# A change to a kernel

A Trainium2 kernel in Tile. Each change is traced through the code before it is run; then its result is given, and at the end why.

## The inputs

From the reference program:

~~~python
D_MODEL = 1024
BATCH = 1
SEQ = 512
DEPTH = 1
DEC_BATCH = 1
DEC_SEQ = 512
PAST_LEN = 128
GRID_W = 64
P_DIM = 256
GLA_HEADS = 4
GLA_DK = 64
GLA_DV = 128
GLA_GATE_RANK = 16
GLA_TAU = 16.0
GLA_CHUNK = 64
ATTN_HEADS = 8
ATTN_KV_HEADS = 2
ATTN_DH = 64
Q_BLOCK = 128
ROPE_THETA = 10000.0
D_FF = 2816
LN_EPS = 1e-5
QK_EPS = 1e-6
GN_EPS = 1e-5
DEEPNORM_ALPHA = (2.0 * DEPTH) ** 0.25
DEEPNORM_BETA = (8.0 * DEPTH) ** -0.25
GLA_QK_W = GLA_HEADS * GLA_DK
GLA_V_W = GLA_HEADS * GLA_DV
ATTN_Q_W = ATTN_HEADS * ATTN_DH
ATTN_KV_W = ATTN_KV_HEADS * ATTN_DH
IN_SPLITS = (GLA_QK_W, GLA_QK_W, GLA_V_W, GLA_V_W, GLA_GATE_RANK, GLA_GATE_RANK, ATTN_Q_W, ATTN_KV_W, ATTN_KV_W)
D_IN = sum(IN_SPLITS)
MIX_W = GLA_V_W + ATTN_Q_W
kernel_name = "hymba_gla_axialrope_gqa_macaron_deepnorm_encoder"
_first_inputs = setup_inputs
_narrow_inputs = setup_inputs
~~~

The reference program's inputs, by name, type and shape:

~~~text
x_prompt: float32 [1, 512, 1024]
x_sample: float32 [1, 512, 1024]
p_prompt: float32 [1, 1, 512, 256]
p_sample: float32 [1, 1, 512, 256]
ffn1_wg: float32 [1, 1024, 2816]
ffn1_wu: float32 [1, 1024, 2816]
ffn1_wd: float32 [1, 2816, 1024]
ln1_g: float32 [1, 1024]
ln1_b: float32 [1, 1024]
w_in: float32 [1, 1024, 2336]
gla_w2f: float32 [1, 16, 256]
gla_b2f: float32 [1, 256]
gla_w2b: float32 [1, 16, 256]
gla_b2b: float32 [1, 256]
gla_gn_g: float32 [1, 128]
q_norm_g: float32 [1, 64]
k_norm_g: float32 [1, 64]
w_out: float32 [1, 1024, 1024]
ln2_g: float32 [1, 1024]
ln2_b: float32 [1, 1024]
ffn2_wg: float32 [1, 1024, 2816]
ffn2_wu: float32 [1, 1024, 2816]
ffn2_wd: float32 [1, 2816, 1024]
ln3_g: float32 [1, 1024]
ln3_b: float32 [1, 1024]
w_pg: float32 [1, 1024, 1024]
b_pg: float32 [1, 1024]
w_pe: float32 [1, 256, 1024]
~~~

## The kernel

This version passes the check below. Parts that the changes do not touch are left out, as marked.

~~~python
from contextlib import ExitStack
import numpy as np
import concourse.bass as bass
import concourse.tile as tile
from concourse import mybir
F32 = mybir.dt.float32
F32R = mybir.dt.float32r
U32 = mybir.dt.uint32
I32 = mybir.dt.int32
AF = mybir.ActivationFunctionType
ALU = mybir.AluOpType
AX = mybir.AxisListType
ALPHA = 2.0 ** 0.25
LN_EPS = 1e-5
QK_EPS = 1e-6
GN_EPS = 1e-5
NT = 4
NKT = 8
PASSES = [(kt, 0, b) for kt in range(NKT) for b in range(2)] + [(kt, 1, 0) for kt in range(NKT)]
NFT = 22
FC = 2
HEADS = 8
GH = 4
PLAN = dict(s0=102,
# ... lines 25 to 28 left out
            A=(157, 159, 160),
# ... lines 30 to 32 left out
NP = NFT // 2
NQ = 2 * NP
LEAD = 2
ORDER = (0, 1, 4, 5, 6, 3, 2)
GROUPS = ((0, 1, 4), (5, 6, 7), (8, 9, 10))
TAIL = (2, 3)
PARTS = ((0, 0), (0, 1), (1, 0))
LOW_UP = (1, 5, 2)
LOW_DOWN = ORDER
def up_order():
    two = lambda p, k: [(2 * p, k), (2 * p + 1, k)]
    out = []
    for p in range(LEAD):
        out += two(p, 0) + two(p, 1)
    for p in range(NP):
        more = LEAD <= p + 1 < NP
        out += two(p, 4) + two(p, 5) + (two(p + 1, 0) if more else []) + two(p, 6)
        out += (two(p + 1, 1) if more else []) + two(p, 3) + two(p, 2)
    return out
class Layer:
    def __init__(self, tc, ctx, d, outs):
        self.tc, self.nc, self.d, self.outs = tc, tc.nc, d, outs
        P = lambda name, bufs, **k: ctx.enter_context(tc.tile_pool(name=name, bufs=bufs, **k))
# ... lines 56 to 59 left out
        self.rp = P("raw", 3)
        self.rx, self.turn = None, 0
        self.sp = P("small", 4)
        self.pm = P("pm", 4, space=bass.MemoryType.PSUM)
        self.pd = P("pd", 4, space=bass.MemoryType.PSUM)
        self.X = {}
        self.Y = {}
        self.table = None
        self.queue, self.raws, self.ready = [], [], []
        self.todo, self.W, self.D, self.XB, self.st = [], {}, {}, [], {}
    def const(self, name, shape, dt=F32):
        t = self.cp.tile(list(shape), dt, name="c_" + name)
        self.nc.sync.dma_start(t, self.d[name])
        return t
    def consts(self, hp):
        nc = self.nc
        C = lambda n, shape, dt=F32: self.cp.tile(list(shape), dt, name="c_" + n)
        def tmp(n, shape):
            t = hp.tile([128, 2, 512], F32R, tag="h", name=n).bitcast(F32).rearrange("p a n -> p (a n)")
            t = t[:, :int(np.prod(shape[1:]))]
            return t.rearrange("p (a b c) -> p a b c", a=4, b=2) if len(shape) == 4 else \
                t.rearrange("p (a b) -> p a b", a=4) if len(shape) == 3 else t
        self.U = self.const("U", (128, 2, 132))
        self.mask = self.const("mask", (128, 2, 128), U32)
        self.gn = self.const("gn", (128, 1))
        self.lnT = self.const("lnT", (128, 48))
        mx = self.const("mx", (128, 2))
        rope = tmp("rope", (128, 4, 2, 64))
        nc.sync.dma_start(rope, self.d["rope"])
        qkg = tmp("qkg", (128, 4, 64))
        nc.sync.dma_start(qkg, self.d["qkg"].partition_broadcast(128))
        self.rope = C("ropeg", (128, 2, 2, 4, 64))
        for i, f in ((0, 0.125), (1, 1.0)):
            for j in range(2):
                g = qkg[:, 2 * i + j].unsqueeze(1).to_broadcast([128, 4, 64])
                nc.vector.scalar_tensor_tensor(self.rope[:, i, j], rope[:, :, j], f, g, ALU.mult, ALU.mult)
        w2 = tmp("w2raw", (128, 512))
        nc.sync.dma_start(w2, self.d["w2"])
        self.w2 = C("w2", (128, 512), F32R)
        nc.scalar.activation(self.w2, w2, AF.Copy)
        u = tmp("w2l", (128, 512))
        nc.vector.tensor_scalar(u, self.w2.bitcast(F32), mx[:, 1:2], None, op0=ALU.mult)
        nc.vector.scalar_tensor_tensor(self.w2, w2, mx[:, 0:1], u, ALU.mult, ALU.add)
    def small(self, n, tag):
        return self.sp.tile([128, n], F32, tag=tag, name=tag)
    def bank_m(self):
        return self.pm.tile([128, 512], F32, tag="pm", name="pm")
    def bank_d(self):
        return self.pd.tile([128, 512], F32, tag="pd", name="pd")
    def split(self, raw, hi, lo, eng=None):
        nc = self.nc
        first = nc.scalar.activation(hi, raw, AF.Copy)
        (eng or nc.vector).tensor_tensor(lo, raw, hi.bitcast(F32), ALU.subtract)
        return first.ins
    def plan(self, srcs):
        self.queue += [src.rearrange("p a n -> p (a n)") if len(src.shape) == 3 else src for src in srcs]
    def raw(self, src):
        self.turn ^= 1
        pool = self.rx if self.rx is not None and self.turn else self.rp
        r = pool.tile([128, 1024], F32, tag="raw", name="raw")
        n = src.shape[1]
        self.nc.sync.dma_start(r[:, :n], src)
        return r[:, :n]
    def piece(self, src, place=None, eng=None):
        w = place() if place else self.wp.tile([128, 2, 512], F32R, tag="w", name="w")
        n = src.shape[1]
        hi = self.split(src, w[:, 0, :n], w[:, 1, :n], eng or self.nc.gpsimd)
        if not place:
            self.last = hi
        return w
    def prefetch(self):
        while len(self.ready) < 4 and (self.raws or self.queue):
            r = self.raws.pop(0) if self.raws else self.raw(self.queue.pop(0))
            n = r.shape[1] // 2
            self.ready += [self.piece(r[:, :n]), self.piece(r[:, n:])]
        while len(self.raws) < 2 and self.queue:
            self.raws.append(self.raw(self.queue.pop(0)))
    def next_w(self):
        self.prefetch()
        return self.ready.pop(0)
    def expln(self, out, in_, func, **k):
        if self.table is None:
            return self.nc.scalar.activation(out, in_, func, **k)
        with self.tc.issue_after(self.table):
            self.lastx = self.nc.scalar.activation(out, in_, func, **k)
            return self.lastx
    def rsqrt(self, v, n, tag):
        nc = self.nc
        t = self.small(n, tag + "a")
        y = self.small(n, tag + "y")
        self.expln(t, v, AF.Ln)
        self.expln(y, t, AF.Exp, scale=-0.5)
        a = self.small(n, tag + "a")
        nc.vector.scalar_tensor_tensor(a, v, -0.5, y, ALU.mult, ALU.mult)
        nc.vector.tensor_tensor(a, a, y, ALU.mult)
        nc.vector.scalar_tensor_tensor(y, a, 1.5, y, ALU.add, ALU.mult)
        return y
# ... lines 157 to 171 left out
    def x_tiles(self, x3, have=()):
        X = dict(have)
        if not X:
            X["raw"] = self.rest()
        for k in (0, 1, 3):
            if k not in X:
                X[k] = self.xp.tile([128, 4, 2, 512], F32R, tag="x", name=f"X{k}")
        for k in (4, 5, 6):
            X[k] = x3.tile([128, 4, 2, 512], F32R, tag=f"x{k}", name=f"X{k}")
        return X
    def rest(self):
        return self.xp.tile([128, 8, 512], F32, tag="x", name="rest")
    def last_x(self, X, src):
        X[2] = self.xp.tile([128, 4, 2, 512], F32R, tag="x", name="X2")
        for k in range(4):
            self.split(src(k), X[2][:, k, 0], X[2][:, k, 1])
    def load_x(self, X):
        nc = self.nc
        sub = lambda o, x, y: nc.vector.tensor_tensor(o, x, y, ALU.subtract)
        raw = {}
        def get(s, k):
            if s == 0:
                raw[0, k] = self.yp.tile([128, 2, 512], F32, tag="y", name="rawx")
            else:
                raw[1, k] = X["raw"][:, 2 * k:2 * k + 2]
            if (s, k) == (0, 0):
                for a in range(2):
                    nc.sync.dma_start(raw[0, 0][:, a], self.d["xT"][s, :, a])
            else:
                nc.sync.dma_start(raw[s, k], self.d["xT"][s, :, 2 * k:2 * k + 2])
        def put(src, i, c):
            t = X[i][:, 2 * c:2 * c + 2]
            self.split(src, t[:, :, 0], t[:, :, 1])
        def s1(c):
            sub(raw[0, c], raw[0, c], raw[1, c])
            nc.vector.tensor_tensor(raw[1, c], raw[1, c], raw[1, 2 + c], ALU.add)
            put(raw[1, c], 4, c)
        def s2(c):
            sub(raw[1, c], raw[1, 2 + c], raw[0, c])
            put(raw[1, c], 5, c)
        def s4():
            for c in range(2):
                sub(raw[0, 2 + c], raw[0, 2 + c], raw[1, c])
            self.last_x(X, lambda k: raw[0, 2 + k // 2][:, k % 2])
        return dict(get=get, first=lambda k: put(raw[0, k], k // 2, k % 2), s1=s1, s2=s2,
                    s3=lambda c: put(raw[0, c], 6, c), a22=lambda c: put(raw[1, 2 + c], 3, c), s4=s4)
    def w_ops(self, b11, b12, b21, b22, place=None):
        def op(i, src, *pre):
            def f(sums=None, low=None):
                for o, x, y in pre:
                    (sums or self.nc.gpsimd).tensor_tensor(o(), x(), y(), ALU.subtract)
                return self.piece(src(), place, low)
            return i, f
        return dict([op(0, b11), op(1, b21), op(4, b11, (b11, b12, b11)), op(5, b11, (b11, b22, b11)),
                     op(6, b12, (b12, b22, b12)), op(3, b21, (b21, b21, b11)), op(2, b22)])
    def need(self, keys, ahead):
        while self.todo and (any(k not in self.W for k in keys) or len(self.W) < ahead):
            key, f = self.todo.pop(0)
            if key is None:
                f()
            else:
                self.W[key] = f()
    def up_work(self, i, X):
        R, ops = {}, {}
        def load(q, e):
            def f():
                R[q, e] = self.raw(self.d[f"wgu{i}"][2 * (q // 2) + e, q % 2].rearrange("p k f -> p (k f)"))
            return None, f
        for q in range(NQ):
            get = lambda e, h, q=q: (lambda: R[q, e][:, 512 * h:512 * h + 512])
            ops[q] = self.w_ops(get(0, 0), get(1, 0), get(0, 1), get(1, 1))
        v = self.nc.vector
        def op(q, k):
            first = i == 1 and (q < 2 or (q < 4 and k < 2))
            return ("up", q, k), lambda: ops[q][k](v if first else None, v if first or k in LOW_UP else None)
        out = []
        if i == 1:
            x = self.load_x(X)
            do = lambda n, *a: (None, lambda: x[n](*a))
            out += [load(0, 0), do("get", 0, 0), load(1, 0), do("get", 0, 1), op(0, 0), do("first", 0), do("first", 1),
                    op(1, 0), do("get", 0, 2), do("get", 0, 3), load(2, 0), load(3, 0), op(0, 1),
                    do("first", 2), do("first", 3), op(1, 1), do("get", 1, 0), do("get", 1, 2), do("get", 1, 1),
                    do("get", 1, 3), load(0, 1), load(1, 1), op(2, 0), op(3, 0), do("s1", 0), op(2, 1), op(3, 1),
                    do("s1", 1), op(0, 4), op(1, 4), do("s2", 0), do("s2", 1), op(0, 5), op(1, 5),
# ... lines 256 to 269 left out
        R, ops, loads = {}, {}, []
# ... lines 271 to 274 left out
        def load(p, e):
            def f():
                if p in TAIL:
                    R[p, e] = spare(e)
                    self.nc.sync.dma_start(R[p, e], src(p, e))
                else:
                    R[p, e] = self.raw(src(p, e))
            return None, f
        low = lambda k: self.nc.vector if k in LOW_DOWN else None
        def op(p, k):
            return ("down", p, k), lambda: ops[p][k](None, low(k))
        def op_tail(p, k):
            def f():
                with self.tc.issue_after(self.last):
                    self.D[p, k] = ops[p][k](None, low(k))
            return None, f
# ... lines 291 to 305 left out
    def up(self, i, X, hs, early):
        nc = self.nc
        A, B, C, U, SG = {}, {}, {}, {}, {}
        add = lambda o, x, y: nc.vector.tensor_tensor(o, x, y, ALU.add)
        def half(n, q):
            if (n, q // 2) not in U:
                U[n, q // 2] = self.yp.tile([128, 2, 512], F32, tag="y", name="u")
            return U[n, q // 2][:, q % 2]
        def use(q, k, src, put=None):
            p, j = divmod(q, 2)
            if (p, k // 2) not in SG:
                SG[p, k // 2] = self.yp.tile([128, 2, 512], F32, tag="y", name="sg")
# ... lines 318 to 367 left out
    def h_ops(self, p, k, SG, hs):
# ... lines 369 to 371 left out
        def out(dst, src):
            n = src.shape[1]
            h = self.yp.tile([128, 2, 512], F32R, tag="y", name="hs")[:, :, :n]
            self.split(src, h[:, 0], h[:, 1])
            nc.sync.dma_start(dst, h.bitcast(F32))
# ... lines 377 to 414 left out
    def big(self):
        self.XB.append(self.xp.tile([128, 4, 2, 512], F32R, tag="x", name="XB"))
        return self.XB[-1]
    def h_load(self, hs, n):
        g, k = divmod(n, 7)
        t = self.XB[n % 4] if n >= 4 else self.big()
        self.nc.sync.dma_start(t[:, 0:3].bitcast(F32), hs[g, ORDER[k]])
    def h_tail(self, hs, s):
        H = {}
        A, B = self.XB[1 - s if s == 0 else 2], self.XB[0 if s == 0 else 3]
        places = [A[:, 0], A[:, 1], A[:, 2], B[:, 0], B[:, 1], B[:, 2],
                  self.XB[1][:, 3] if s == 0 else self.wp.tile([128, 2, 512], F32R, tag="w", name="w")]
        for k, t in zip(ORDER, places):
            H[k] = t.rearrange("p a n -> p (a n)").rearrange("p (g h n) -> p g h n", g=2, h=2)
            self.nc.sync.dma_start(H[k].bitcast(F32), hs["t", s, k])
        return H
    def stat(self, s, t, dd):
        if s not in self.st:
            self.st[s] = self.sp.tile([128, NT, 2, 6], F32, tag="bn", name="bn", bufs=2)
        self.nc.vector.bn_stats(self.st[s][:, t, dd], self.Y[s, t][:, dd * 512:(dd + 1) * 512])
    def down(self, hs, rows, residual, ln):
        nc = self.nc
        GOES = {0: (0, 0), 1: (0, 0), 5: (0, 1), 4: (1, 1), 6: (1, 1), 3: (1, 0), 2: (0, 1)}
        touched, banks = set(), {}
        residual = list(residual)
        def evac(s, t, dd, bank):
            if (s, t) not in self.Y:
                self.Y[s, t] = self.yp.tile([128, 1024], F32, tag="y", name=f"Y{s}{t}")
            yv = self.Y[s, t][:, dd * 512:(dd + 1) * 512]
            if (s, t, dd) in touched:
                nc.vector.tensor_tensor(yv, yv, bank, ALU.add)
            else:
                touched.add((s, t, dd))
                if rows:
                    nc.vector.tensor_tensor(yv, bank, rows[1][:, dd * 512:(dd + 1) * 512], ALU.add)
                else:
                    nc.scalar.activation(yv, bank, AF.Copy)
# ... lines 452 to 469 left out
        for n in range(21):
# ... lines 471 to 476 left out
            D = [self.W.pop(x) for x in keys]
            H = [self.XB[n % 4][:, j] for j in range(3)]
# ... lines 479 to 484 left out
        HT = [self.h_tail(hs, s) for s in range(2)]
        self.rx = None
        first = ln(0)
        for s in range(2):
            banks.clear()
            for k in ORDER:
                H = [HT[s][k][:, g] for g in range(2)]
# ... lines 492 to 498 left out
    def spills(self, i):
        D = self.tc.dram_tile
        hs = {(g, k): D([128, 3, 2, 512], F32, name=f"hs{i}_{g}_{k}") for g in range(3) for k in range(7)}
        hs.update({("t", s, k): D([128, 2, 2, 256], F32, name=f"hs{i}_t{s}_{k}") for s in range(2) for k in range(7)})
        return hs
    def ffn(self, i, ysrc, ln, have=(), mid=None, rows=None):
        P = lambda name, bufs: self.tc.tile_pool(name=f"{name}{i}", bufs=bufs, reuse_waits="tile")
        hs = self.spills(i)
        self.D, self.XB, self.st = {}, [], {}
        tail_places = []
        def place():
            if not tail_places:
                tail_places.extend(["h"] * 11 + ["x2", "x3", "w"])
            x = tail_places.pop(0)
            pool = self.hp if x == "h" else self.wp
            return self.XB[int(x[1])][:, 3] if x[0] == "x" else pool.tile([128, 2, 512], F32R, tag=x, name="dt")
        def spare(e):
            return self.hp.tile([128, 1024], F32, tag="h", name="dr")
        with P("x3", 1) as x3:
            X = self.XO = self.x_tiles(x3, have)
            self.todo = self.up_work(i, X) + self.down_work(i, place, spare)
            yield from self.up(i, X, hs, {1: lambda: [self.h_load(hs, n) for n in range(2)]})
        with P("hp", 13) as hp:
            self.hp = hp
            self.Y = {}
            for n in (2, 3):
                self.h_load(hs, n)
            if mid:
                mid(hp)
            g = rows(hp) if rows else None
            rt = [hp.tile([128, 1024], F32, tag="h", name="r") for _ in range(2)]
            def fetch(s, t):
                self.nc.sync.dma_start(rt[t % 2], ysrc(s, t))
            def res(s, t):
                y, r = self.Y[s, t], rt[t % 2]
                if g:
                    self.nc.vector.tensor_tensor(r, r, g[0], ALU.mult)
                self.nc.vector.scalar_tensor_tensor(y, r, 2.0 * ALPHA, y, ALU.mult, ALU.add)
            todo = []
            for n in range(2 * NT):
                todo += [(2 * n + (6 if n > 1 else 3), lambda a=divmod(n, NT): fetch(*a)), (2 * n + 9, lambda a=divmod(n, NT): res(*a))]
            todo.sort(key=lambda x: x[0])
            yield from self.down(hs, g, todo, ln)
    def row(self, i, j, t):
        src = self.d["lnw"][2 * (i - 1) + j:2 * (i - 1) + j + 1, :]
        self.nc.sync.dma_start(t, src.partition_broadcast(128).rearrange("p a n -> p (a n)"))
        return t
    def ln_scale(self, s, eps, fast=False):
        nc = self.nc
        mv = self.sp.tile([128, 2, NT], F32, tag="mv", name="mv", bufs=2)
        for t in range(NT):
            nc.vector.bn_aggr(mv[:, :, t], self.st[s][:, t])
        del self.st[s]
        v = self.small(NT, "lnv")
        nc.vector.tensor_scalar_add(v, mv[:, 1], eps)
        return mv[:, 0], (self.rsqrt if fast else self.rsqrt_dve)(v, NT, "ln")
    def ln_z(self, s, t, m, r):
        y = self.Y[s, t]
        self.nc.vector.tensor_scalar(y, y, m[:, t:t + 1], r[:, t:t + 1], op0=ALU.subtract, op1=ALU.mult)
    def affine(self, z, g, b):
        self.nc.vector.tensor_tensor(z, z, g, ALU.mult)
        self.nc.vector.tensor_tensor(z, z, b, ALU.add)
    def turn_k(self, s, i, k):
        nc = self.nc
        p = self.bank_d()
        for t in range(NT):
            nc.tensor.transpose(p[:, t * 128:(t + 1) * 128], self.Y[s, t][:, k * 128:(k + 1) * 128], self.ident)
        c = 16 * (i - 1) + k
        nc.scalar.activation(p, p, AF.Identity, scale=self.lnT[:, c:c + 1], bias=self.lnT[:, c + 8:c + 9])
        return p
    def flip(self, s, i, name, raw=None):
        nc = self.nc
        self.X[s] = [self.xp.tile([128, 4, 2, 512], F32R, tag="x", name=f"{name}{s}{j}") for j in range(2)]
        for k in range(8):
            p = self.turn_k(s, i, k)
            x = self.X[s][k // 4][:, k % 4]
            nc.scalar.activation(x[:, 0], p, AF.Copy)
            nc.vector.tensor_tensor(x[:, 1], p, x[:, 0].bitcast(F32), ALU.subtract)
            if raw is not None:
                nc.scalar.activation(raw[:, k], p, AF.Copy)
            yield
    def flip_second(self, s, i):
# ... lines 581 to 583 left out
        for k in range(4):
            p21 = self.turn_k(s, i, k)
            p22 = self.turn_k(s, i, k + 4)
            def put(j, src):
                x = X[j][:, k]
                nc.scalar.activation(x[:, 0], src, AF.Copy)
                nc.vector.tensor_tensor(x[:, 1], src, x[:, 0].bitcast(F32), ALU.subtract)
            a11, a12 = X["raw"][:, k], X["raw"][:, 4 + k]
            if k % 2 == 0:
                r = self.yp.tile([128, 2, 512], F32, tag="y", name="r22")
# ... lines 594 to 606 left out
    def tok_group(self, s, nq, width, kt0, evac):
        nc = self.nc
        banks = [self.bank_m() for _ in range(NT)]
        for q in range(nq):
            w = [self.next_w()[:, :, :width] for _ in range(2)]
            for t in range(NT):
                for a in range(2):
                    kt = kt0 + 2 * q + a
                    x = self.X[s][kt // 4][:, kt % 4]
                    for m, (i, j) in enumerate(((0, 0), (0, 1), (1, 0))):
                        nc.tensor.matmul(banks[t][:, :width], x[:, i, t * 128:(t + 1) * 128], w[a][:, j],
                                         start=(q == 0 and a == 0 and m == 0),
                                         stop=(q == nq - 1 and a == 1 and m == 2))
                    if q == nq - 1 and a == 1:
                        evac(t, banks[t])
                    yield
class Middle:
    def __init__(self, L, ctx, h1):
        self.L, self.tc, self.nc, self.d = L, L.tc, L.nc, L.d
        tc = self.tc
        P = lambda name, bufs: ctx.enter_context(tc.tile_pool(name=name, bufs=bufs, reuse_waits="tile"))
# ... lines 628 to 631 left out
        nc = self.nc
        self.spill = {}
        for s in range(2):
            for n in ("gv", "G", "l"):
                self.spill[n, s] = [tc.dram_tile([128, 512], F32, name=f"sp_{n}{s}{t}") for t in range(NT)]
            self.spill["gqk", s] = [tc.dram_tile([128, 512], F32, name=f"sp_gqk{s}{t}") for t in range(4)]
            self.spill["h1", s] = h1[s]
        self.op = P("o", 4)
        self.mix, self.Q, self.K = {}, {}, {}
    def m8(self, name, shape, dt=F32):
        return self.p8.tile(list(shape), dt, tag="m8", name=name)
    def m2(self, name, dt=F32, shape=(128, 512)):
        return self.p2.tile(list(shape), dt, tag="m2", name=name)
    def ev(self, name):
        return self.ep.tile([128, 512], F32, tag="ev", name=name)
    def put(self, n, s, t, tl):
        self.nc.sync.dma_start(self.spill[n, s][t], tl)
    def g_gr(self, s):
        def evac(t, b):
            g = self.ev("gr")
            self.nc.scalar.activation(g, b, AF.Silu)
            self.put("G", s, t, g)
        return self.L.tok_group(s, 4, 512, 0, evac)
    def preload(self):
        name = "natural_log_exp_and_others"
        self.L.table = self.tc.keep_in_program_order(self.nc.scalar.preload_act_table_set(name)).ins
    def g_gv(self, s):
        def evac(t, b):
            g = self.ev("gv")
            self.nc.scalar.activation(g, b, AF.Copy)
            self.put("gv", s, t, g)
        return self.L.tok_group(s, 4, 512, 0, evac)
    def g_gqk(self, s):
        nc, L = self.nc, self.L
        for u in range(4):
            w = [L.next_w().rearrange("p h (k f) -> p h k f", k=4) for _ in range(2)]
            p = L.bank_m()
            for kt in range(NKT):
                x = L.X[s][kt // 4][:, kt % 4]
                for m, (a, b) in enumerate(((0, 0), (0, 1), (1, 0))):
                    nc.tensor.matmul(p, w[kt // 4][:, a, kt % 4], x[:, b], start=(kt == 0 and m == 0),
                                     stop=(kt == NKT - 1 and m == 2))
                if kt == NKT - 1:
                    g = self.ev("gqk")
                    nc.scalar.activation(g, p, AF.Copy, scale=0.125 if u < 2 else 1.0)
                    self.put("gqk", s, u, g)
                yield
    def rms(self, ss, n, div, eps, tag):
        v = self.L.small(n, tag + "v")
        self.nc.vector.tensor_scalar(v, ss, 1.0 / div, eps, op0=ALU.mult, op1=ALU.add)
        return (self.L.rsqrt if self.L.table is not None else self.L.rsqrt_dve)(v, n, tag)
    def norm_rope(self, x, n, i):
        nc = self.nc
        nt = x.shape[1]
        ss = self.L.small(nt * n, f"ss{i}")
        for t in range(nt):
            sq = self.m2("sq")[:, :n * 64]
            nc.scalar.activation(sq, x[:, t], AF.Square)
            nc.vector.tensor_reduce(ss[:, t * n:(t + 1) * n], sq.rearrange("p (h c) -> p h c", h=n), AX.X, ALU.add)
        r = self.rms(ss, nt * n, 64.0, QK_EPS, f"qk{i}")
        return r
    def rope_tok(self, x, r, n, i, t):
        nc = self.nc
        h3 = lambda a: a.rearrange("p (h c) -> p h c", h=n)
        nc.vector.tensor_tensor(h3(x), h3(x), r.unsqueeze(2).to_broadcast([128, n, 64]), ALU.mult)
        sw = self.m2("sw")[:, :n * 64]
        v = lambda a: a.rearrange("p (h x a c) -> p h x a c", h=n, x=2, a=2)
        tb = self.L.rope[:, i, 1, t].rearrange("p (x a c) -> p x a c", x=2, a=2)
        for a in range(2):
            nc.gpsimd.tensor_tensor(v(sw)[:, :, :, a], v(x)[:, :, :, 1 - a],
                                    tb[:, :, a].unsqueeze(1).to_broadcast([128, n, 2, 16]), ALU.mult)
        nc.vector.tensor_tensor(h3(x), h3(x), self.L.rope[:, i, 0, t].unsqueeze(1).to_broadcast([128, n, 64]), ALU.mult)
        nc.vector.tensor_tensor(x, x, sw, ALU.add)
    def akvz(self, s, out):
        nc, L = self.nc, self.L
        V = self.vp.tile([128, 2, NT, 128], F32R, tag="v", name="V")
        kr = self.kp.tile([128, NT, 128], F32, tag="kr", name="kr")
        zt = self.sp.tile([128, NT, 32], F32, tag="zt", name="zt", bufs=2)
        out += [kr, V, zt]
        def evac(t, b):
            vv = b[:, 128:256].rearrange("p (k c) -> p k c", k=2)
            nc.scalar.activation(kr[:, t], b[:, 0:128], AF.Copy)
            nc.scalar.activation(V[:, :, t, 0:64], vv, AF.Copy)
            nc.scalar.activation(zt[:, t], b[:, 256:288], AF.Copy)
            nc.vector.tensor_tensor(V[:, :, t, 64:128], vv, V[:, :, t, 0:64].bitcast(F32), ALU.subtract)
# ... lines 717 to 720 left out
    def aq(self, s, out):
        qr = [self.L.yp.tile([128, 2, 512], F32, tag="y", name="qr") for _ in range(2)]
        out += qr
        def evac(t, b):
            self.nc.scalar.activation(qr[t // 2][:, t % 2], b, AF.Copy)
            if t % 2:
                r = self.norm_rope(qr[t // 2], HEADS, 0)
                for u in range(2):
                    self.rope_tok(qr[t // 2][:, u], r[:, u * HEADS:(u + 1) * HEADS], HEADS, 0, t - 1 + u)
        return self.L.tok_group(s, 4, 512, 0, evac)
    def decay(self, s, zt):
        nc, L = self.nc, self.L
# ... lines 733 to 736 left out
        z = self.sp.tile([128, 512], F32R, tag="zT", name="zT", bufs=1)
# ... lines 738 to 751 left out
    def qk_stacks(self, s, qr, kr, order):
        nc, L = self.nc, self.L
        t2 = lambda n: L.yp.tile([128, 2, 512], F32R, tag="y", name=n)
        Q, K = {}, {}
        Q[0], Q[1], K[0], Q[2], Q[3], K[1] = [t2(n) for n in ("Q0", "Q1", "K0", "Q2", "Q3", "K1")]
        self.Q[s], self.K[s] = Q, K
        for hp in order:
            p = L.bank_d()
            for t in range(NT):
                src = kr[:, t] if hp is None else qr[t // 2][:, t % 2, hp * 128:(hp + 1) * 128]
                nc.tensor.transpose(p[:, t * 128:(t + 1) * 128], src, L.ident)
            for i in range(2):
                own, oth = slice(64 * i, 64 * i + 64), slice(64 - 64 * i, 128 - 64 * i)
                if hp is None:
                    for r in (own, oth):
                        nc.scalar.activation(K[i][r, 0], p[own], AF.Copy)
                    for r in (own, oth):
                        nc.vector.tensor_tensor(K[i][r, 1], p[own], K[i][own, 0].bitcast(F32), ALU.subtract)
                else:
                    q = Q[hp]
                    nc.scalar.activation(q[own, i], p[own], AF.Copy)
                    nc.vector.tensor_tensor(q[oth, i], p[own], q[own, i].bitcast(F32), ALU.subtract)
            yield
    def attn(self, V, free):
        nc, L = self.nc, self.L
        for s in range(2):
            self.mix[s, 1] = L.xp.tile([128, 4, 2, 512], F32R, tag="x", name="mixA")
        units = [(s, h, qp) for s in range(2) for h in range(HEADS) for qp in range(2)]
        P, O, PT, done = {}, {}, {}, []
        def front(f, *a):
            with self.tc.high_priority(200):
                f(*a)
        def scores(u, j):
            s, h, qp = units[u]
            ts = slice((2 * qp + j) * 128, (2 * qp + j + 1) * 128)
            S = L.bank_d()
# ... lines 788 to 790 left out
            nm = self.sp.tile([128, 1], F32, tag="nm", name="nm", bufs=6)
            nc.vector.tensor_reduce(nm, S, AX.X, ALU.max, negate=True)
            p = self.m2("P")
            sm = self.sp.tile([128, 1], F32, tag="sm", name="sm", bufs=6)
# ... lines 795 to 798 left out
        def flip(u, j):
            S = L.bank_d().rearrange("p (a n) -> p a n", a=NT)
            for kt in range(NT):
                nc.tensor.transpose(S[:, kt], P[u, j][:, kt * 128:(kt + 1) * 128], L.ident)
            if j == 0:
                PT[u] = self.m8("PT", (128, 2, NT, 256), F32R)
            pt = PT[u][:, :, :, j * 128:(j + 1) * 128]
            nc.scalar.activation(pt[:, 0], S, AF.Copy)
            nc.vector.tensor_tensor(pt[:, 1], S, pt[:, 0].bitcast(F32), ALU.subtract)
        def values(u):
            s, h, qp = units[u]
            i, qs = h % 2, slice(qp * 256, qp * 256 + 256)
            if u % 4 == 0:
                O[u // 4] = self.op.tile([128, 512], F32, tag="o", name="o")
# ... lines 813 to 823 left out
        def finish(u):
            front(values, u)
            while done and free():
                mx, g, o = done.pop(0)
                nc.scalar.activation(mx[:, g, 0], o, AF.Copy)
                nc.vector.tensor_tensor(mx[:, g, 1], o, mx[:, g, 0].bitcast(F32), ALU.subtract)
# ... lines 830 to 844 left out
    def gla(self, s):
        nc, L = self.nc, self.L
        f, bw = slice(0, 64), slice(64, 128)
        T = {}
        def pre(hp):
            if hp == 0:
                T["mx"] = L.xp.tile([128, 4, 2, 512], F32R, tag="x", name="mixG")
                self.mix[s, 0] = T["mx"]
                T["A"] = self.vp.tile([128, 2, NT, 128], F32, tag="v", name="A")
# ... lines 854 to 861 left out
            R = [self.sp.tile([128, 8], F32, tag=f"R{e}", name=f"R{e}", bufs=2) for e in range(2)]
            E = self.m8("E", (128, 2, 2, 512))
# ... lines 864 to 866 left out
            for dr in range(2):
                sc = self.sp.tile([128, 2, 8], F32, tag="sc", name="sc")
# ... lines 869 to 880 left out
                ex = self.sp.tile([128, 7], F32, tag="ex", name="ex")
# ... lines 882 to 891 left out
        def one(h):
            cs = slice(h * 128, (h + 1) * 128)
            gv = self.m2("gvh", shape=(128, NT, 128))
            G = self.m2("Gh", shape=(128, NT, 128))
# ... lines 896 to 899 left out
            R = T["R", h]
# ... lines 901 to 906 left out
            U = [L.bank_d().rearrange("p (c n) -> p c n", c=4) for _ in range(2)]
# ... lines 908 to 912 left out
            W = T["W"][:, h % 2]
# ... lines 914 to 925 left out
            A = T["A"][:, h % 2]
            S = [L.bank_d().rearrange("p (a n) -> p a n", a=NT) for _ in range(2)]
# ... lines 928 to 954 left out
        def two_b(h):
            G, mx = T["h", h][1], T["mx"]
            b = L.bank_d()
            for t in range(NT):
                nc.tensor.transpose(b[:, t * 128:(t + 1) * 128], G[:, t], L.ident)
            nc.scalar.activation(mx[:, h, 0], b, AF.Identity, scale=self.L.gn)
            nc.vector.scalar_tensor_tensor(mx[:, h, 1], b, self.L.gn, mx[:, h, 0].bitcast(F32), ALU.mult, ALU.subtract)
            yield
        return pre, one, two_a, two_b
    def pe(self, out):
        nc, L, pT = self.nc, self.L, {}
        for s in range(2):
            pT[s] = self.m8("pT", (128, 2, 2, 512), F32R)
            r = L.raw(self.d["pT"][s].rearrange("p a n -> p (a n)")).rearrange("p (a n) -> p a n", a=2)
            L.split(r, pT[s][:, :, 0], pT[s][:, :, 1])
        yield
        for dd in range(2):
            w = [L.next_w() for _ in range(2)]
            for s in range(2 - dd):
                for t in range(NT):
                    b = L.bank_m()
                    for a in range(2):
                        for m, (i, j) in enumerate(PARTS):
                            nc.tensor.matmul(b, pT[s][:, a, i, t * 128:(t + 1) * 128], w[a][:, j],
                                             start=(a == 0 and m == 0), stop=(a == 1 and m == 2))
                        if a == 0:
                            yield
                    e = self.ev("pe")
                    nc.scalar.activation(e, b, AF.Copy)
                    nc.sync.dma_start(out[s, dd][t], e)
                    yield
    def wout(self, s, part):
        nc, L = self.nc, self.L
        if part == 1:
            for t in range(NT):
                y = L.yp.tile([128, 1024], F32, tag="y", name=f"h{s}{t}")
                nc.sync.dma_start(y, self.spill["h1", s][t])
                L.Y[s, t] = y
        L.X[s] = [self.mix.get((s, 0)), self.mix.get((s, 1))]
        for dd in range(2):
            def evac(t, b):
                yv = L.Y[s, t][:, dd * 512:(dd + 1) * 512]
                if part == 1:
                    nc.vector.scalar_tensor_tensor(yv, yv, ALPHA, b, ALU.mult, ALU.add)
                else:
                    nc.vector.tensor_tensor(yv, yv, b, ALU.add)
                    L.stat(s, t, dd)
            yield from L.tok_group(s, 2, 512, 4 * part, evac)
class Ticker:
    def __init__(self, gen):
        self.gen, self.n, self.left = gen, 0, True
    def to(self, n):
        while self.left and self.n < n:
            self.left = next(self.gen, self) is not self
            self.n += self.left
    def end(self):
        self.to(1 << 30)
    def put(self, side, at):
        for n in at:
            self.to(n)
            next(side)
    def place(self, side, at):
        self.put(side, at)
        assert next(side, self) is self
    def weave(self, side, pieces, target):
        start = self.n
        for k in range(pieces):
            assert next(side, self) is not self
            self.to(min(target, start + (target - start) * (k + 1) // pieces))
def merge(gen, inserts):
    k = 0
    for _ in gen:
        yield
        k += 1
        while inserts and inserts[0][0] <= k:
            next(inserts.pop(0)[1])
            yield
def build(tc, d, outs):
    nc = tc.nc
    ctx = ExitStack()
    with ctx:
        L = Layer(tc, ctx, d, outs)
# ... lines 1037 to 1040 left out
        for part in (1, 1, 0, 0):
            L.plan([d["wout"][dd, 2 * part + q] for dd in range(2) for q in range(2)])
        L.plan([d["wpe"][dd] for dd in range(2)])
        pe = {(s, dd): [tc.dram_tile([128, 512], F32, name=f"sp_pe{s}{dd}{t}") for t in range(NT)]
              for s, dd in ((0, 0), (1, 0), (0, 1))}
        up_ticks = NQ * 28
        tail = up_ticks + 21 * 12 + 28
        dram = lambda n: {s: [tc.dram_tile([128, 1024], F32, name=f"sp_{n}{s}{t}") for t in range(NT)] for s in range(2)}
        h1, z2 = dram("h1"), dram("z2")
        def ln_tail(i, rx):
            L.rows = []
            def f(s):
                m, r = L.ln_scale(s, 4 * LN_EPS)
                for t in range(NT):
                    L.ln_z(s, t, m, r)
                    if t == 1:
                        if s == 0 and i == 3:
                            L.rows += [L.row(i, j, rx.tile([128, 1024], F32, tag="raw", name="lnr")) for j in range(2)]
                        yield
                yield
            return f
        def mid(hp):
            L.ident = L.const("ident", (128, 128))
            L.consts(hp)
        with tc.tile_pool(name="rx1", bufs=3, reuse_waits="tile") as L.rx:
            ffn = Ticker(L.ffn(1, lambda s, t: d["x"][s, t * 128:(t + 1) * 128, :], ln_tail(1, L.rx), mid=mid))
            first = L.flip(0, 1, "h1T")
            ffn.put(first, [tail + n for n in (19, 22, 25, 28)])
            ffn.end()
        with ExitStack() as mctx:
            M = Middle(L, mctx, h1)
            o0, q0, o1, q1 = [], [], [], []
            def projections():
# ... lines 1074 to 1085 left out
                yield from M.wout(0, 0)
            main = Ticker(projections())
            lnr = M.m8("lnr", (128, 2, 1024))
            for j in range(2):
                L.row(1, j, lnr[:, j])
            def h1_rows(s):
                for t in range(NT):
                    L.affine(L.Y[s, t], lnr[:, 0], lnr[:, 1])
                    M.put("h1", s, t, L.Y[s, t])
                    yield
            main.place(first, (1, 5, 9, 13))
            main.to(32)
            for _ in L.later:
                pass
            main.weave(h1_rows(0), 4, 48)
            main.weave(L.flip(1, 1, "h1T"), 8, 84)
            main.weave(h1_rows(1), 4, 100)
            main.to(PLAN["s0"])
            main.weave(M.qk_stacks(0, q0, o0[0], (None, 0, 1, 2, 3)), 5, PLAN["s1"])
            main.to(130)
            M.preload()
            A, B = M.gla(0), M.gla(1)
            A00 = A[0](0)
            attn = M.attn((o0[1], o1[1]), lambda: main.n > 256)
            sB = M.qk_stacks(1, q1, o1[0], (0, 1, 2, None, 3))
            d0, d1 = M.decay(0, o0[2]), M.decay(1, o1[2])
# ... lines 1112 to 1115 left out
            for k, n in PLAN["seg"]:
                main.weave(side, k - p, n)
                main.to(n)
                p = k
            assert next(side, None) is None, p
            def order():
# ... lines 1122 to 1152 left out
                yield from B[3](3)
            main.weave(order(), 60 - len(PLAN["A"]) + PLAN["b"][0] + PLAN["b"][1], PLAN["end"])
            main.end()
            def ln2(s, fast):
                m, r = L.ln_scale(s, LN_EPS, fast)
                for t in range(NT):
                    L.ln_z(s, t, m, r)
                    nc.sync.dma_start(z2[s][t], L.Y[s, t])
            ln2(0, True)
            main = Ticker(M.wout(1, 0))
            main.to(14)
            raw = L.rest()
            side = M.pe(pe)
            next(side)
            main.weave(L.flip(0, 2, "h2T", raw), 8, 32)
            main.end()
            ln2(1, False)
            for _ in side:
                pass
        L.table = None
        have = {0: L.X[0][0], 1: L.X[0][1], "raw": raw}
        def rows2(hp):
            t = [hp.tile([128, 1024], F32, tag="h", name="lnr") for _ in range(2)]
            g = [L.row(2, j, t[j]) for j in range(2)]
            nc.vector.tensor_scalar(g[1], g[1], 2.0 * ALPHA, None, op0=ALU.mult)
            return g
        for s in range(2):
            for dd in range(2):
                L.plan(quarters(d["wpg"][dd]) + ([] if (s, dd) in pe else [d["wpe"][dd]]))
        L.rx = ctx.enter_context(tc.tile_pool(name="rx2", bufs=3, reuse_waits="tile"))
        ffn = Ticker(L.ffn(2, lambda s, t: z2[s][t], ln_tail(3, L.rx), have, rows=rows2))
        ffn.place(L.flip_second(1, 2), (1, 7, 14, 21))
        first = L.flip(0, 3, "h3T")
        ffn.put(first, [tail + n for n in (19, 22, 25, 28)])
        ffn.end()
        with ExitStack() as fctx:
            fp = fctx.enter_context(tc.tile_pool(name="fin", bufs=1, reuse_waits="tile"))
            bpg = fp.tile([128, 1024], F32, tag="bpg", name="bpg")
            nc.sync.dma_start(bpg, d["bpg"].partition_broadcast(128).rearrange("p a n -> p (a n)"))
            pT = fp.tile([128, 2, 2, 512], F32R, tag="pT", name="pT")
            praw = fp.tile([128, 2, 512], F32, tag="praw", name="praw")
            nc.sync.dma_start(praw, d["pT"][1])
            L.split(praw, pT[:, :, 0], pT[:, :, 1])
            def finish():
                for s in range(2):
                    for dd in range(2):
                        ds = slice(dd * 512, (dd + 1) * 512)
                        early = (s, dd) in pe
                        g, e = {}, {}
                        if early:
                            for t in range(NT):
                                e[t] = fp.tile([128, 512], F32, tag="pe", name="pe", bufs=4)
                                nc.sync.dma_start(e[t], pe[s, dd][t])
                        def evac(t, bank):
                            g[t] = fp.tile([128, 512], F32, tag="g", name="g", bufs=4)
                            nc.vector.tensor_tensor(g[t], bpg[:, ds], bank, ALU.add)
                            nc.scalar.activation(g[t], g[t], AF.Sigmoid)
                        yield from L.tok_group(s, 4, 512, 0, evac)
                        if not early:
                            w = [L.next_w() for _ in range(2)]
                        for t in range(NT):
                            L.affine(L.Y[s, t][:, ds], L.rows[0][:, ds], L.rows[1][:, ds])
                            n = 256 if (s, dd, t) == (1, 1, NT - 1) else 512
                            for c in range(0, 512, n):
                                gc = g[t][:, c:c + n]
                                oc = slice(dd * 512 + c, dd * 512 + c + n)
                                if early:
                                    p = e[t]
                                else:
                                    p = L.bank_d()[:, :n]
                                    for a in range(2):
                                        for m, (i, j) in enumerate(PARTS):
                                            nc.tensor.matmul(p, pT[:, a, i, t * 128:(t + 1) * 128], w[a][:, j, c:c + n],
                                                             start=(a == 0 and m == 0), stop=(a == 1 and m == 2))
                                        yield
                                nc.vector.tensor_tensor(gc, gc, p, ALU.mult)
                                nc.vector.tensor_tensor(gc, gc, L.Y[s, t][:, oc], ALU.add)
                                nc.sync.dma_start(outs[s][t * 128:(t + 1) * 128, oc], gc)
            for _ in L.later:
                pass
            main = Ticker(finish())
            main.place(first, (2, 7, 12, 17))
            main.to(24)
            main.weave(L.flip(1, 3, "h3T"), 8, 56)
            main.end()
def constants():
    f = np.float32
# ... lines 1240 to 1242 left out
    U = np.zeros((128, 2, 132), f)
    same = ch[:, None] == ch[None, :]
# ... lines 1245 to 1259 left out
    C = np.concatenate([np.cos(ar), np.cos(ar), np.cos(ac), np.cos(ac)], 1)
    S = np.concatenate([-np.sin(ar), np.sin(ar), -np.sin(ac), np.sin(ac)], 1)
# ... lines 1262 to 1307 left out
def kernel(**inputs):
    import concourse.bacc as bacc
    from concourse.bass_utils import run_bass_kernel_spmd
    arrays = layout(inputs)
    nc = bacc.Bacc("TRN2", target_bir_lowering=False, num_devices=1)
    d = {k: nc.dram_tensor("in_" + k, v.shape, mybir.dt.from_np(v.dtype), kind="ExternalInput").ap()
         for k, v in arrays.items()}
    outs = [nc.dram_tensor(f"out_{i}", (512, 1024), F32, kind="ExternalOutput").ap() for i in range(2)]
    with tile.TileContext(nc) as tc:
        build(tc, d, outs)
    r = run_bass_kernel_spmd(nc, [{"in_" + k: v for k, v in arrays.items()}], core_ids=[0])
    return tuple(r.results[0][f"out_{i}"][None] for i in range(2))
~~~

## The check

Each version is built for the chip and then run in the instruction-level simulator with its race detector on. The run must end, and the outputs must be finite and agree with the reference within bounds. A version can fail by a data race, a semaphore race, a deadlock, NaN or inf, wrong values, a read of memory that it has not written, or a refusal by the build. The simulator fills memory that was never written with NaN and refuses most reads of bytes that still belong to an earlier tile. Tile gives a tile its slot at its first write; tiles of one tag take their slots in the order in which the code first writes them, while other ready work may be reordered; a deadlock over slots is found when the kernel is built.

## Change 1, to the kernel above

~~~diff
--- before.py
+++ after.py
@@ -66,6 +66,8 @@
         self.Y = {}
         self.table = None
         self.queue, self.raws, self.ready = [], [], []
+        self.lows = None
+        self.first = {}
         self.todo, self.W, self.D, self.XB, self.st = [], {}, {}, [], {}
     def const(self, name, shape, dt=F32):
         t = self.cp.tile(list(shape), dt, name="c_" + name)
@@ -131,7 +133,7 @@
         while len(self.ready) < 4 and (self.raws or self.queue):
             r = self.raws.pop(0) if self.raws else self.raw(self.queue.pop(0))
             n = r.shape[1] // 2
-            self.ready += [self.piece(r[:, :n]), self.piece(r[:, n:])]
+            self.ready += [self.piece(r[:, :n], eng=self.lows), self.piece(r[:, n:], eng=self.lows)]
         while len(self.raws) < 2 and self.queue:
             self.raws.append(self.raw(self.queue.pop(0)))
     def next_w(self):
@@ -235,6 +237,9 @@
         R, ops = {}, {}
         def load(q, e):
             def f():
+                if (q, e) in self.first:
+                    R[q, e] = self.first.pop((q, e))
+                    return
                 R[q, e] = self.raw(self.d[f"wgu{i}"][2 * (q // 2) + e, q % 2].rearrange("p k f -> p (k f)"))
             return None, f
         for q in range(NQ):
@@ -644,13 +649,13 @@
         return self.p2.tile(list(shape), dt, tag="m2", name=name)
     def ev(self, name):
         return self.ep.tile([128, 512], F32, tag="ev", name=name)
-    def put(self, n, s, t, tl):
-        self.nc.sync.dma_start(self.spill[n, s][t], tl)
+    def put(self, n, s, t, tl, queue=None):
+        (queue or self.nc.sync).dma_start(self.spill[n, s][t], tl)
     def g_gr(self, s):
         def evac(t, b):
             g = self.ev("gr")
             self.nc.scalar.activation(g, b, AF.Silu)
-            self.put("G", s, t, g)
+            self.put("G", s, t, g, self.nc.scalar)
         return self.L.tok_group(s, 4, 512, 0, evac)
     def preload(self):
         name = "natural_log_exp_and_others"
@@ -659,7 +664,7 @@
         def evac(t, b):
             g = self.ev("gv")
             self.nc.scalar.activation(g, b, AF.Copy)
-            self.put("gv", s, t, g)
+            self.put("gv", s, t, g, self.nc.scalar)
         return self.L.tok_group(s, 4, 512, 0, evac)
     def g_gqk(self, s):
         nc, L = self.nc, self.L
@@ -674,7 +679,7 @@
                 if kt == NKT - 1:
                     g = self.ev("gqk")
                     nc.scalar.activation(g, p, AF.Copy, scale=0.125 if u < 2 else 1.0)
-                    self.put("gqk", s, u, g)
+                    self.put("gqk", s, u, g, self.nc.scalar)
                 yield
     def rms(self, ss, n, div, eps, tag):
         v = self.L.small(n, tag + "v")
@@ -970,7 +975,7 @@
         yield
         for dd in range(2):
             w = [L.next_w() for _ in range(2)]
-            for s in range(2 - dd):
+            for s in (1 - dd,):
                 for t in range(NT):
                     b = L.bank_m()
                     for a in range(2):
@@ -1042,7 +1047,7 @@
             L.plan([d["wout"][dd, 2 * part + q] for dd in range(2) for q in range(2)])
         L.plan([d["wpe"][dd] for dd in range(2)])
         pe = {(s, dd): [tc.dram_tile([128, 512], F32, name=f"sp_pe{s}{dd}{t}") for t in range(NT)]
-              for s, dd in ((0, 0), (1, 0), (0, 1))}
+              for s, dd in ((1, 0), (0, 1))}
         up_ticks = NQ * 28
         tail = up_ticks + 21 * 12 + 28
         dram = lambda n: {s: [tc.dram_tile([128, 1024], F32, name=f"sp_{n}{s}{t}") for t in range(NT)] for s in range(2)}
@@ -1062,6 +1067,7 @@
         def mid(hp):
             L.ident = L.const("ident", (128, 128))
             L.consts(hp)
+        L.lows = nc.vector
         with tc.tile_pool(name="rx1", bufs=3, reuse_waits="tile") as L.rx:
             ffn = Ticker(L.ffn(1, lambda s, t: d["x"][s, t * 128:(t + 1) * 128, :], ln_tail(1, L.rx), mid=mid))
             first = L.flip(0, 1, "h1T")
@@ -1089,18 +1095,21 @@
             for j in range(2):
                 L.row(1, j, lnr[:, j])
             def h1_rows(s):
-                for t in range(NT):
-                    L.affine(L.Y[s, t], lnr[:, 0], lnr[:, 1])
-                    M.put("h1", s, t, L.Y[s, t])
+                for t in range(NT + 2):
+                    if t < NT:
+                        L.affine(L.Y[s, t], lnr[:, 0], lnr[:, 1])
+                    if t >= 2:
+                        M.put("h1", s, t - 2, L.Y[s, t - 2])
                     yield
             main.place(first, (1, 5, 9, 13))
             main.to(32)
             for _ in L.later:
                 pass
-            main.weave(h1_rows(0), 4, 48)
+            main.weave(h1_rows(0), 6, 50)
             main.weave(L.flip(1, 1, "h1T"), 8, 84)
-            main.weave(h1_rows(1), 4, 100)
+            main.weave(h1_rows(1), 6, 101)
             main.to(PLAN["s0"])
+            L.lows = None
             main.weave(M.qk_stacks(0, q0, o0[0], (None, 0, 1, 2, 3)), 5, PLAN["s1"])
             main.to(130)
             M.preload()
@@ -1167,6 +1176,8 @@
             main.weave(L.flip(0, 2, "h2T", raw), 8, 32)
             main.end()
             ln2(1, False)
+            for q in range(3):
+                L.first[q, 0] = L.raw(d["wgu2"][2 * (q // 2), q % 2].rearrange("p k f -> p (k f)"))
             for _ in side:
                 pass
         L.table = None
@@ -1189,20 +1200,24 @@
             fp = fctx.enter_context(tc.tile_pool(name="fin", bufs=1, reuse_waits="tile"))
             bpg = fp.tile([128, 1024], F32, tag="bpg", name="bpg")
             nc.sync.dma_start(bpg, d["bpg"].partition_broadcast(128).rearrange("p a n -> p (a n)"))
-            pT = fp.tile([128, 2, 2, 512], F32R, tag="pT", name="pT")
-            praw = fp.tile([128, 2, 512], F32, tag="praw", name="praw")
-            nc.sync.dma_start(praw, d["pT"][1])
-            L.split(praw, pT[:, :, 0], pT[:, :, 1])
+            pT = {}
+            for s in range(2):
+                pT[s] = fp.tile([128, 2, 2, 512], F32R, tag=f"pT{s}", name=f"pT{s}")
+                praw = fp.tile([128, 2, 512], F32, tag="praw", name="praw")
+                nc.sync.dma_start(praw, d["pT"][s])
+                L.split(praw, pT[s][:, :, 0], pT[s][:, :, 1])
             def finish():
                 for s in range(2):
                     for dd in range(2):
                         ds = slice(dd * 512, (dd + 1) * 512)
                         early = (s, dd) in pe
                         g, e = {}, {}
+                        def fetch(t):
+                            e[t] = fp.tile([128, 512], F32, tag="pe", name="pe", bufs=3)
+                            nc.sync.dma_start(e[t], pe[s, dd][t])
                         if early:
-                            for t in range(NT):
-                                e[t] = fp.tile([128, 512], F32, tag="pe", name="pe", bufs=4)
-                                nc.sync.dma_start(e[t], pe[s, dd][t])
+                            for t in range(3):
+                                fetch(t)
                         def evac(t, bank):
                             g[t] = fp.tile([128, 512], F32, tag="g", name="g", bufs=4)
                             nc.vector.tensor_tensor(g[t], bpg[:, ds], bank, ALU.add)
@@ -1222,10 +1237,12 @@
                                     p = L.bank_d()[:, :n]
                                     for a in range(2):
                                         for m, (i, j) in enumerate(PARTS):
-                                            nc.tensor.matmul(p, pT[:, a, i, t * 128:(t + 1) * 128], w[a][:, j, c:c + n],
+                                            nc.tensor.matmul(p, pT[s][:, a, i, t * 128:(t + 1) * 128], w[a][:, j, c:c + n],
                                                              start=(a == 0 and m == 0), stop=(a == 1 and m == 2))
                                         yield
                                 nc.vector.tensor_tensor(gc, gc, p, ALU.mult)
+                                if early and t == 0:
+                                    fetch(3)
                                 nc.vector.tensor_tensor(gc, gc, L.Y[s, t][:, oc], ALU.add)
                                 nc.sync.dma_start(outs[s][t * 128:(t + 1) * 128, oc], gc)
             for _ in L.later:
~~~

### Trace

**Step 1. Hunks, in order.**
- `__init__`: adds `self.lows = None` and `self.first = {}`.
- `prefetch`: passes `eng=self.lows` to `piece`.
- `up_work.load`: takes a tile out of `self.first` when its key is there, else calls `self.raw`.
- `put`: gains a `queue`; G, gv and gqk spills go to `nc.scalar`.
- `pe`: the loop over s becomes `(1 - dd,)`; the dict `pe` loses (0, 0).
- `L.lows = nc.vector` before the first ffn, `None` after s0.
- `h1_rows`: six pieces, store two pieces behind the affine; weave targets 50 and 101.
- After `ln2(1, False)`: three `L.raw` loads of wgu2, kept in `L.first`.
- Final part: `pT` per s, tag pe with 3 bufs, `fetch(3)` after the first product.

**Step 2. Low halves on VectorE.** `piece` does `eng or self.nc.gpsimd`, so None keeps GpSimd. With `nc.vector` the instruction is `tensor_tensor(lo, raw, hi.bitcast(F32), ALU.subtract)`, all SBUF, starting at partition 0. `split` already uses VectorE by default with the same operands. Legal; the dependencies are tracked on the tiles.

**Step 3. Spills on the ScalarE queue.** `g` is written by an activation and read by a DMA issued from ACT. The Trainium skill's DMA page states that ACT issues HWDGE transfers like SP, and that issue order is no completion order. Is the later DRAM read ordered? The spills are `tc.dram_tile`s, so read-after-write is tracked there, and `g` is released by its DMA. Nothing is unordered.

**Step 4. `h1_rows`.** t runs 0 to 5: affine at 0..3, store of t-2 at 2..5, six yields, and `weave` takes six. From 32 to 50 the ticks after each piece are 35, 38, 41, 44, 47, 50. Each store still follows its affine. The second call ends at 101, below s0=102. Y tiles live slightly longer, but a store waits for nothing that needs their slots.

**Step 5. `pe` and its keys.** dd=0 gives s=1, key (1,0); dd=1 gives s=0, key (0,1). Both are in the dict. For (0,0) the final plan adds `d["wpe"][0]` after the quarters, and `not early` takes two `next_w`, which is one raw. Eight wpg pieces plus two agree with the consumption. The extra 8 yields move the start of s=1 from tick 64 to 72, after flip(1,3) ends at 56.

**Step 6. Final pool.** `pT` grows by 8 KiB and pe shrinks by 2 KiB: 4+16+4+6+8 = 38 KiB. It stands where hp had 13 × 4 = 52 KiB, so space closes. The one `praw` slot is freed by `split` before the second load. `fetch(3)` takes the slot of e[0], whose reader `tensor_tensor(gc, gc, p, ALU.mult)` is traced just before. The early groups have n=512 at t=0, so there is one call each.

**Step 7. Which pool holds the three early loads?** `raw` picks `self.rx if self.rx is not None and self.turn else self.rp`. `down` sets `self.rx = None` before `ln(0)`, and the printed code sets it again only with pool rx2, after the Middle block. So (0,0), (1,0), (2,0) all go to `self.rp = P("raw", 3)`: all three slots.

**Step 8. Does the rest of `pe` need a raw slot behind them?** Before the last `next_w` of `wout(1, 0)` five pieces remain, that one and four of wpe. Pieces come in pairs, so `ready` has 5 and then 4; raws and queue are empty. The two pT raws were taken in `next(side)`. `for _ in side` therefore calls no `raw`. That closes.

**Step 9. The second ffn's raws.** `load` pops the three. Every other load calls `raw`, now alternating between rx2 (3 slots) and rp (3 slots, all held). When is an rp slot free? `w_ops` uses R[q,0] as b11 and b21: ops 0, 1, 4, 5 and last 3, `(b21, b21, b11)`. Ops 4 and 5 subtract with b12 and b22, that is, R[q,1]. So R[0,0] is held until op (0,3), which needs R[0,1]; R[1,0] likewise needs R[1,1].

**Step 10. What must be live at once.** `up_order` with LEAD 2 gives (0,0),(1,0),(0,1),(1,1),(2,0),(3,0),(2,1),(3,1) first, then (0,4),(1,4),(0,5),(1,5), and op 3 later. Thus R[0,0], R[1,0], R[2,0], R[3,0], R[0,1], R[1,1] are all held before the first op 3. That is six tiles for six slots, met exactly when alternation puts three in each pool.

Now three sit in rp and the other three alternate: rx, rp, rx or rp, rx, rp. In either parity at least one goes to rp, as its fourth live tile.

**Step 11. Can that fourth tile wait?**
- If it is (0,1): op (0,4) lacks its input, so (0,3) never runs and (0,0) stays; (1,3) comes behind (0,4) in the order of tag w.
- If it is (1,1): op (1,4) stalls, and its w tile precedes those of (0,5) and (0,3).
- If it is (3,0): ops (3,0) and (3,1) stall, and their w tiles precede (0,4).
- Could (2,0) free first? Its op 3 is further down the order.

Each wait returns to itself through slots of tag "raw" and the order of tag "w". The list of ops for i=2 is left out; the printed list for i=1 has the same shape, and the order of consumption is printed.

**Step 12. Weighing.** The spills, `h1_rows`, `pe` and the final pool hold. The three early loads fill one pool of three while the alternation sends another needed tile there. The forecast is a deadlock over raw slots, found when the kernel is built. The remaining doubt is the unseen order of ops for i=2.

Verdict before the run: it deadlocks (chance of passing: 14 in 100).

### Result

The version deadlocked.

~~~text
DeadlockException: Deadlock detected!
Tile raw_10461 (needed by I-10462, InstDMACopy from kernel.py::123) is waiting for a slot of tag 'raw' (without tag= or offset=, a tile's tag is its name) of pool 'raw' (bufs=3); all of that tag's slots are held by raw_10323, raw_10325, raw_10327.
Tile raw_11101 (needed by I-11102, InstDMACopy from kernel.py::123) is waiting for a slot of tag 'raw' (without tag= or offset=, a tile's tag is its name) of pool 'rx2' (bufs=3); all of that tag's slots are held by raw_10463, raw_10814, raw_10858.
Tile X2_10680 (needed by I-10681, InstActivation from kernel.py::113) is waiting for a slot of tag 'x' of pool 'x' (bufs=4); all of that tag's slots are held by X3_10457, h2T00_10140, h2T01_10141, rest_10129.
If the tiles on a line above must be live at the same time, raise bufs= for their tag or give some of them another tag.
  line 1333, in kernel: with tile.TileContext(nc) as tc:
~~~

## Trying a fix

Steps 7, 10 and 11 found it: raw_10323, raw_10325 and raw_10327 are the early loads filling pool raw; raw_10461 is the fourth tile alternation sends there. Pool rx2's stalled raw_11101 and tag x's X2_10680 are likely consequences. The next three loads must use rx2.

~~~diff
--- before.py
+++ after.py
@@ -69,4 +69,5 @@
         self.lows = None
         self.first = {}
+        self.owed = 0
         self.todo, self.W, self.D, self.XB, self.st = [], {}, {}, [], {}
     def const(self, name, shape, dt=F32):
@@ -118,5 +119,6 @@
     def raw(self, src):
         self.turn ^= 1
-        pool = self.rx if self.rx is not None and self.turn else self.rp
+        pool = self.rx if self.rx is not None and (self.turn or self.owed) else self.rp
+        self.owed = max(0, self.owed - 1)
         r = pool.tile([128, 1024], F32, tag="raw", name="raw")
         n = src.shape[1]
@@ -1192,4 +1194,5 @@
                 L.plan(quarters(d["wpg"][dd]) + ([] if (s, dd) in pe else [d["wpe"][dd]]))
         L.rx = ctx.enter_context(tc.tile_pool(name="rx2", bufs=3, reuse_waits="tile"))
+        L.owed = len(L.first)
         ffn = Ticker(L.ffn(2, lambda s, t: z2[s][t], ln_tail(3, L.rx), have, rows=rows2))
         ffn.place(L.flip_second(1, 2), (1, 7, 14, 21))
~~~

The three early tiles stay in rp and the next three loads take the three rx2 slots, so the six tiles of step 10 fit. The first pair then frees two slots in each pool, and turn still flips on every call, so later loads alternate with their former parity. No space is added. The unseen load order for i=2, and a fault in the final pool that the deadlock hid, remain the risks. Chance of passing: 82 in 100.

The patched version passed the check.

The run confirms that the patched version builds and agrees with the reference; it was not run on a chip. The patch cures the fault for the check and keeps the early loads; no ordering edge is written. "must use rx2" holds only while `P("raw", 3)` stands. A fourth slot there would not be enough: in the order rp, rx, rp, the alternation sends two of the next three loads to rp, so five tiles would be live in it. It would need five slots, if space allows. "frees two slots in each pool" rests on the left-out order for i=2. The final-pool hunks were not tested alone.

## Why change 1 failed

The rule comes from the code and the message: three slots in a pool cannot serve a fourth tile that is needed before the first release, however many slots the other pool has. Before the change every load went through `raw` inside the second ffn, with `self.rx` set, and the strict alternation gave each pool three of the six tiles.

On a chip. The build stops while the instructions are being ordered, so no program exists and nothing reaches a chip.

The trace in hindsight. Steps 7, 9, 10 and 11 decided it. The message settles the parity: the first new tile waits for rp, as in the trace's "rp, rx, rp" case. The doubt about the unseen op list for i = 2 is not fully settled; the message and the patched version's pass are consistent with the order of loads printed for i = 1. Step 5 rests on left-out `quarters`. Recounted: 35 to 50 in steps of 3, 38 KiB against 52, 64 to 72 ticks, five pieces then four. No second fault was named; the spill, `pe` and final-pool edits stand in the patched version, which passed.

To carry over. When loads are hoisted ahead of a loop whose tiles alternate between two pools, check which pool each hoisted tile lands in and which pools the loads after it are sent to, then count live tiles per pool, not in total, up to the first release.
